# A change to a kernel

A Trainium2 kernel in raw Bass for eight cores. Each change is traced through the code before it is run; then its result is given, and at the end why.

## The inputs

From the reference program:

~~~python
D_MODEL = 1024
BATCH = 4
SEQ = 4096
DEPTH = 1
N_META = 16
CONV_WIDTH = D_MODEL
CONV_KERNEL = 31
POOL_WIDTH = D_MODEL
POOL_WINDOWS = (2, 4, 8, 16)
N_POOL_GROUPS = len(POOL_WINDOWS)
POOL_GROUP_DIM = POOL_WIDTH // N_POOL_GROUPS
N_BRANCHES = 2
D_FF = int(math.ceil(8 * D_MODEL / 3 / 256) * 256)
D_IN = 2 * CONV_WIDTH + POOL_WIDTH + N_BRANCHES * D_MODEL
RMS_EPS = 1e-6
LN_EPS = 1e-5
kernel_name = "hybrid_conv_pool_gated_encoder_block"
def setup_inputs(seed: int = 0) -> dict:
    key = jax.random.key(seed)
    ks = jax.random.split(key, 24)
    f32 = jnp.float32
    L, D = DEPTH, D_MODEL
    def nrm(k, shape, fan_in):
        return jax.random.normal(k, shape, f32) * (fan_in ** -0.5)
    def gain(k, shape):
        return 1.0 + 0.05 * jax.random.normal(k, shape, f32)
    return {
        "x": jax.random.normal(ks[0], (BATCH, SEQ, D), f32),
        "meta_tokens": jax.random.normal(ks[1], (N_META, D), f32),
        "g_mix": gain(ks[2], (L, D)),
        "w_in": nrm(ks[3], (L, D, D_IN), D),
        "b_gate": 0.02 * jax.random.normal(ks[4], (L, N_BRANCHES * D), f32),
        "w_dw": nrm(ks[5], (L, CONV_KERNEL, CONV_WIDTH), CONV_KERNEL),
        "b_dw": 0.02 * jax.random.normal(ks[6], (L, CONV_WIDTH), f32),
        "ln_g": gain(ks[7], (L, CONV_WIDTH)),
        "ln_b": 0.02 * jax.random.normal(ks[8], (L, CONV_WIDTH), f32),
        "w_conv_out": nrm(ks[9], (L, CONV_WIDTH, D), CONV_WIDTH),
        "w_pool": nrm(ks[10], (L, N_POOL_GROUPS, POOL_GROUP_DIM, POOL_GROUP_DIM), POOL_GROUP_DIM),
        "pool_scale": gain(ks[11], (L, POOL_WIDTH)),
        "w_pool_out": nrm(ks[12], (L, POOL_WIDTH, D), POOL_WIDTH),
        "w_o": nrm(ks[13], (L, D, D), D),
        "g_ffn": gain(ks[14], (L, D)),
        "w_ffn_gate": nrm(ks[15], (L, D, D_FF), D),
        "w_ffn_up": nrm(ks[16], (L, D, D_FF), D),
        "w_ffn_down": nrm(ks[17], (L, D_FF, D), D_FF),
        "g_final": gain(ks[18], (D,)),
    }
~~~

## The kernel

This version passes the check below. Parts that the changes do not touch are left out, as marked.

~~~python
import collections
import numpy as np
import concourse.bass as bass
import concourse.mybir as mybir
from concourse.bass_utils import run_bass_kernel_spmd
F32 = mybir.dt.float32
BF16 = mybir.dt.bfloat16
ALU = mybir.AluOpType
AF = mybir.ActivationFunctionType
D = 1024
KC = 8
SEQ = 4096
BATCH = 4
NMETA = 16
DFF = 2816
NFC = DFF // 128
NCORES = 8
TOK = 2048
TT = 512
NB = TOK // TT
# ... lines 21 to 23 left out
EXT = NPC * PW
# ... lines 25 to 31 left out
NSLOT = 9
NZT = 21
PIECES = ((0, 256), (256, 256), (512, 256), (768, 416), (1184, 448), (1632, 448))
NX = len(PIECES)
RW = TOK // 2 + 12
# ... lines 37 to 42 stand in the diff
PC_COLS = 96
START = """q00 q01 q03 q02 a00 a01 a02 a03 S0 q11 n00 q10 n01 a10 q12 q13 a11 a12 t00 a13 t02 S1 t01 q23 n10 t03
q21 q22 n11 t04 q20 t12 a21 a20 t15 t05 a22 a23 t10 S2 q33 q30 q31 t11 q32 n20 t13 n21 a30 t14 t16 t06 t21 t22 t23
# ... lines 46 to 52 left out
class Plan:
    def __init__(self):
        self.order = []
# ... lines 56 to 67 left out
    def put(self, *name):
        self.order.append(name)
    def pump(self, n):
        for _ in range(n):
# ... lines 72 to 91 left out
    def weight_names(self):
        w = self.weights
        w += [f"pool{c}" for c in range(KC)]
        for c in range(KC):
            w += [f"val{c}", f"gate{c}"]
        w += ["gA0", "gA1", "gB0", "wpl0", "wpl1", "wpl2", "wpl3", "po0", "po1", "gB1"]
        w += [f"po{n}" for n in range(2, KC - 1)]
        w += ["gA2", "co0", "gB2", "co1"]
# ... lines 100 to 107 stand in the diff
            if self.nld < len(self.weights):
                self.put("ld", self.nld)
                self.nld += 1
    def release(self, *names):
        for n in names:
            self.freed.append(n)
            self.load()
# ... lines 115 to 187 left out
        self.ztile("po7")
# ... lines 189 to 251 left out
    def gate(self, n, c, b):
        self.ztile((n, c, b))
        self.put(n, c, b)
# ... lines 255 to 264 left out
    def fold(self, g):
# ... lines 266 to 268 left out
        if g < 3:
            self.release(f"wpl{g}", f"po{2 * g}", f"po{2 * g + 1}")
        else:
            self.zfree.append((self.z["po7"], ("fold", 3, 1, 1)))
# ... lines 273 to 318 stand in the diff
        k = name[0]
        if k == "t":
            return [(name, [f"pool{name[2]}"])]
# ... lines 322 to 329 left out
            return [(name, [f"wpl{g}", f"po{2 * g}", f"po{2 * g + 1}"])]
        if k == "lnst":
            return [(("lm", name[1]), []), (("lq", name[1]), [])]
# ... lines 333 to 339 stand in the diff
    def count(self):
        self.nth = {}
        kinds = collections.Counter()
        self.tile, self.bank, self.before, self.final = {}, {}, {}, {}
        had = {}
        ring = 0
        for name in self.order:
            kinds[name[0]] += 1
            self.nth[name] = kinds[name[0]]
            for key, weights in self.tiles_of(name):
# ... lines 350 to 356 stand in the diff
                had[ring % 6] = key
                ring += 1
# ... lines 359 to 366 left out
class Queue:
    def __init__(self, engine):
        self.engine = engine
        self.passed = {}
    def wait_ge(self, sem, value):
        if value > self.passed.get(id(sem), 0):
            self.passed[id(sem)] = value
            self.engine.wait_ge(sem, value)
def build_nc():
    nc = bass.Bass("TRN2", target_bir_lowering=False)
    plan = Plan()
    nth, tile, z = plan.nth, plan.tile, plan.z
    def din(name, shape, dt=F32):
        return nc.dram_tensor(name, list(shape), dt, kind="ExternalInput")
# ... lines 381 to 387 left out
    w_fg = din("w_ffn_gate", [NFC, 128, 1024])
    w_fu = din("w_ffn_up", [NFC, 128, 1024])
# ... lines 390 to 394 left out
    out_d = nc.dram_tensor("out", [NB, 128, KC * TT], F32, kind="ExternalOutput")
# ... lines 396 to 398 left out
    top = nc.sbuf_top
    cur = [(nc.sbuf_base + 63) // 64 * 64]
    def at(name, shape, dt, off):
        t = nc.alloc_sbuf_tensor_at(name, list(shape), dt, offset=off)
        assert off + int(np.prod(shape[1:])) * mybir.dt.size(dt) <= top, (name, off, top)
        return t
# ... lines 405 to 411 left out
    pc = alloc("pc_s", [128, PC_COLS], F32)
    ones = alloc("ones_s", [128, 128], F32)
    invc = alloc("invc_s", [128, 32], F32)
# ... lines 415 to 418 left out
    oA = reserve(KC * EXT * 2)
    oB = reserve(KC * EXT * 4)
    oM = reserve(KC * TOK * 2)
    oW = reserve(16384)
    oS = reserve(NSLOT * 2048)
    oZ = reserve(NZT * 2048)
# ... lines 425 to 437 left out
    pmask = at("pmask_s", [128, 128], F32, oW + 8192)
# ... lines 439 to 447 left out
    aT = [at(f"aT{i}", [128, 2, HE], BF16, oZ + 24064 + i * EXT * 2) for i in range(2)]
    s12 = [at(f"s{i + 1}", [128, S_W], F32, oZ + 32384 + i * S_W * 4) for i in range(2)]
    zt = [at(f"zt{i}", [128, TT], F32, oZ + i * 2048) for i in range(NZT)]
    po7 = at("po7t", [128, 1024], BF16, oZ + z["po7"] * 2048)
# ... lines 452 to 472 stand in the diff
    d_rep = [sem(f"d_rep{i}") for i in range(6)]
    d_rg = [[sem(f"d_rg{h}_{c}") for c in range(KC)] for h in range(2)]
    d_xr = [sem(f"d_xr{b}") for b in range(NB)]
# ... lines 476 to 490 stand in the diff
    def par(ap):
        return ap.rearrange("p (e x) -> p e x", e=2)
    def alt(ap):
        return ap.rearrange("p (x e) -> p e x", e=2)
    def w(name, k):
        return (po7 if name == "po7" else slot[plan.slot[name]])[:, k * 128:(k + 1) * 128]
    def wps(g, km):
        return slot[plan.slot[f"wpl{g}"]][:, km * 512:km * 512 + 256]
    def bank(key):
        if key in (("lm", 0), ("lq", 0)):
            return ps[6 if key[0] == "lm" else 7]
        return ps[plan.bank[key]]
# ... lines 503 to 524 left out
    def far(h):
        return [g for g in range(NG) if (g % 3 if h else g % 2)]
# ... lines 527 to 534 stand in the diff
            return a_psb, nth[key]
        if k == "gt":
            return a_sg, nth[("vg",) + key[1:]]
# ... lines 538 to 547 left out
        if k == "fold":
            return (v_weff, (nth[key] + 1) // 2) if key[3] else (a_weff, (nth[key] + 1) // 2)
        if k == "lm":
            return a_ln, 4
        if k == "lq":
# ... lines 553 to 558 stand in the diff
            return v_f, nth[("gu",) + key[1:]]
        if k == "fd":
            return v_h2, nth[key]
# ... lines 562 to 579 left out
    def tensor(e):
        q = Queue(e)
        def empty(key):
            if plan.before[key] is not None:
                s, v = freed(plan.before[key])
                q.wait_ge(s, v)
        def loaded(name):
            if name == "po7":
                q.wait_ge(d_po7, 16)
            else:
                q.wait_ge(d_slot[plan.slot[name]], plan.loads[name])
# ... lines 591 to 599 left out
        for t in plan.order:
# ... lines 601 to 658 left out
            elif k == "lnst":
                h = t[1]
                tok = slice(h * TT, (h + 1) * TT)
# ... lines 662 to 667 left out
            elif k == "fold":
# ... lines 669 to 671 left out
                q.wait_ge(g_wps, 2 * (g + 1))
# ... lines 673 to 676 left out
            elif k == "wo":
# ... lines 678 to 680 left out
                def pair(i):
                    q.wait_ge(v_merge, 2 * nth["C", i, b])
                    return w(f"wo{c}", i), mrg[i][b]
                chain_of(bank(t)[:], pair)
            elif k == "rs":
# ... lines 686 to 708 stand in the diff
                n = t[1]
                m = FD_PARTS[n][2]
                if n < 4:
                    q.wait_ge(v_sumo, sumo(n, 7))
# ... lines 713 to 727 stand in the diff
        def act(out, in_, func, bias=None, scale=1.0):
            if bias is None:
                return e.activation(out=out, in_=in_, func=func, scale=scale)
            return e.activation(out=out, in_=in_, func=func, scale=scale, bias=bias)
        q.wait_ge(v_const, 3)
        act(warm[:], e_rms, AF.Ln, bias=e_rms)
        for t in plan.order:
            k = t[0]
            if k == "q":
                _, p, h = t
                if p > 0 or h < 2:
                    o, n = PIECES[p]
                    q.wait_ge(d_x[p], 16)
                    act(sqx[:, 2 * h:2 * h + 2, o:o + n], xb[p][:, 2 * h:2 * h + 2, :], AF.Square).then_inc(a_sqx, 1)
            elif k == "S":
                p = t[1]
                st = ps[6][:, 0:PIECES[p][1]]
# ... lines 745 to 761 left out
            elif k == "cv":
                _, g, h = t
                tok = slice(h * TT, (h + 1) * TT)
# ... lines 765 to 771 left out
            elif k in "AB":
# ... lines 773 to 777 left out
                col = c + (KC if k == "B" else 0)
# ... lines 779 to 782 left out
                    q.wait_ge(t_done, max(tile[t], tile["lq", 1]))
                    q.wait_ge(a_ln, 8)
                    act(weff[:, 2 * g + ki, 0:512], bank(t)[:], AF.Copy).then_inc(a_weff, 1)
            elif k == "lnst":
                h = t[1]
                tok = slice(h * TT, (h + 1) * TT)
                q.wait_ge(t_done, tile["lq", h])
                act(acc_q[:, tok], bank(("lm", h))[:], AF.Square).then_inc(a_ln, 1)
                act(zt[z["mean", h]][:], bank(("lm", h))[:], AF.Copy).then_inc(a_ln, 1)
            elif k == "lnr":
                h = t[1]
                tok = slice(h * TT, (h + 1) * TT)
# ... lines 795 to 798 left out
            elif k == "si":
                _, h, c = t
                q.wait_ge(v_ln, ln_at(h, 2 * c + 1))
                for g in (2 * c, 2 * c + 1):
                    act(actX[g][h], d_sb[g][:, h * TT:(h + 1) * TT], AF.Silu, bias=pc[:, PC_LNB + g:PC_LNB + g + 1],
                        scale=pc[:, PC_LNG + g:PC_LNG + g + 1]).then_inc(a_silu, 1)
            elif k == "wo":
                _, b, c = t
                q.wait_ge(v_h1, nth[t])
                if c == 0:
                    if b > 1:
                        q.wait_ge(t_done, tile["rs", b - 2])
                    out = ac1[b % 2]
                else:
                    if c > 3:
                        q.wait_ge(g_sumh, sumh(b, c - 3))
                    elif b > 0:
                        q.wait_ge(g_sumh, sumh(b - 1, {1: 7, 2: 5, 3: 6}[c]))
                    out = sq1[c % 3]
                act(out[:], h1b[b][:, c, :], AF.Square).then_inc(a_sqh, 1)
# ... lines 819 to 837 stand in the diff
                q.wait_ge(v_h2, nth[t])
# ... lines 839 to 851 stand in the diff
                m = FD_PARTS[n][2]
                q.wait_ge(t_done, tile[t])
                if n < 4:
                    if n > 0:
                        q.wait_ge(d_r[0], 16 * n)
                    act(rq[0][:, 0:m // 4], ps[6][:, 0:m // 4], AF.Ln, bias=e_rms).then_inc(a_rso, 1)
                    q.wait_ge(a_rso, 2 * n + 1)
# ... lines 859 to 868 stand in the diff
                    m = FD_PARTS[n][2]
                    q.wait_ge(d_r[1], 16 * (n + 1))
                    if n > 0:
                        q.wait_ge(v_out, KC * n)
                    act(ps[7][:, 0:m], rb[:, 0:m], AF.Copy).then_inc(a_take, 1)
    def vector(e):
        q = Queue(e)
        def tt(out, a, b, op):
            return e.tensor_tensor(out=out, in0=a, in1=b, op=op)
        def stt(out, a, s, b, op0, op1):
            return e.scalar_tensor_tensor(out=out, in0=a, scalar=s, in1=b, op0=op0, op1=op1)
        e.memset(ones[:], 1.0 / D).then_inc(v_const, 1)
        e.memset(eps[:, 0:1], RMS_EPS).then_inc(v_const, 1)
        e.memset(eps[:, 1:2], LN_EPS).then_inc(v_const, 1)
# ... lines 883 to 918 left out
        for t in plan.order:
# ... lines 920 to 974 left out
            elif k == "lnst":
                h = t[1]
                tok = slice(h * TT, (h + 1) * TT)
                q.wait_ge(t_done, tile["lq", h])
# ... lines 979 to 1003 left out
                    q.wait_ge(t_done, max(tile[t], tile["lq", 1]))
# ... lines 1005 to 1013 left out
            elif k == "C":
                _, c, b = t
                za, zb = zt[z["A", c, b]][:], zt[z["B", c, b]][:]
                q.wait_ge(t_done, tile[t])
                q.wait_ge(a_tanh, TANH["A", c, b])
                stt(za, za, 1.0, bank(t)[:], ALU.add, ALU.mult).then_inc(v_merge, 1)
                q.wait_ge(v_pool, nth["P", c, b])
                q.wait_ge(v_merge, 2 * nth[t] - 1)
                tt(mrg[c][b], za, zb, ALU.add).then_inc(v_merge, 1)
            elif k == "wo":
                _, b, c = t
                h = h1b[b][:, c, :]
                q.wait_ge(t_done, tile[t])
                q.wait_ge(d_xr[b], 16)
                stt(h, bank(t)[:], 0.5, h, ALU.mult, ALU.add).then_inc(v_h1, 1)
            elif k == "vn":
# ... lines 1030 to 1045 stand in the diff
                x = h2b[b % 3][:, c, o:o + m]
                q.wait_ge(t_done, tile[t])
# ... lines 1048 to 1062 stand in the diff
    def gpsimd(e):
        q = Queue(e)
        source = {}
        for c in range(KC):
            source |= {f"pool{c}": w_in.ap()[16 + c], f"val{c}": w_in.ap()[c], f"gate{c}": w_in.ap()[8 + c],
                       f"gA{c}": w_in.ap()[24 + c], f"gB{c}": w_in.ap()[32 + c], f"po{c}": w_po.ap()[c],
# ... lines 1069 to 1076 stand in the diff
                p = t[1]
                if p:
                    o, n = PIECES[p]
                    e.dma_start(out=xb[p][:].rearrange("p k t -> p (k t)"),
                                in_=xp_d.ap()[:, KC * o:KC * (o + n)]).then_inc(d_x[p], 16)
            elif k == "ld":
                name = plan.weights[t[1]]
                s = plan.slot[name]
                if t[1] >= NSLOT:
                    q.wait_ge(t_done, plan.final[plan.freed[t[1] - NSLOT]])
                    q.wait_ge(d_slot[s], plan.loads[name] - 16)
                e.dma_start(out=(slotf if name[:3] == "wpl" else slot)[s][:], in_=source[name]).then_inc(d_slot[s], 16)
# ... lines 1089 to 1111 left out
            elif k == "po7":
                q.wait_ge(v_acc, 30)
                e.dma_start(out=po7[:], in_=w_po.ap()[7]).then_inc(d_po7, 16)
            elif k == "sub":
                _, h, g = t
                d = d_sb[g][:, h * TT:(h + 1) * TT]
                q.wait_ge(a_ln, 2 * h + 2)
                e.tensor_tensor(out=d, in0=d, in1=zt[z["mean", h]][:], op=ALU.subtract).then_inc(g_sub, 1)
            elif k == "xr":
                b = t[1]
                if b == 0:
                    q.wait_ge(t_done, tile["P", 7, 3])
                    e.dma_start(out=h1b[0][:].rearrange("p k t -> p (k t)"), in_=xr_d.ap()[0]).then_inc(d_xr[0], 16)
            elif k == "wo":
                _, b, c = t
                if c > 0:
                    a = ac1[b % 2][:]
# ... lines 1129 to 1139 stand in the diff
        e.dma_start(out=xb[0][:].rearrange("p k t -> p (k t)"), in_=xp_d.ap()[:, 0:KC * PIECES[0][1]]).then_inc(d_x[0], 16)
        e.dma_start(out=pc[:], in_=pc_d.ap()).then_inc(d_pc, 16)
        e.dma_start(out=invc[:], in_=ic_d.ap()).then_inc(d_invc, 16)
        for t in plan.order:
            k = t[0]
            if k == "setup":
                q.wait_ge(v_u, KC * NX)
                e.dma_start(out=pmask[:], in_=pm_d.ap()).then_inc(d_pmask, 16)
            elif k == "im":
# ... lines 1149 to 1151 left out
                if c == 1:
                    q.wait_ge(v_win, max(windows(6), windows(7)))
# ... lines 1154 to 1165 left out
            elif k == "si":
                _, h, c = t
                q.wait_ge(a_silu, 2 * nth[t])
# ... lines 1169 to 1171 left out
            elif k == "xr":
                b = t[1]
                if b == 1:
                    q.wait_ge(d_slot[plan.slot["wo7"]], plan.loads["wo7"])
                if b:
                    q.wait_ge(t_done, tile["P", 7, 3])
                    if b == 2:
                        q.wait_ge(v_merge, 2 * nth["C", 7, 3])
                    e.dma_start(out=h1b[b][:].rearrange("p k t -> p (k t)"), in_=xr_d.ap()[b]).then_inc(d_xr[b], 16)
# ... lines 1181 to 1194 stand in the diff
                m = FD_PARTS[n][2]
                if n < 4:
                    q.wait_ge(a_rso, 2 * n + 2)
                    e.dma_start(out=r_d.ap()[n:n + 1, 0:m].rearrange("o (j m) -> (o j) m", j=4),
                                in_=rq[1][0::32, 0:m // 4]).then_inc(d_r[0], 16)
                    q.wait_ge(d_r[0], 16 * (n + 1))
                    if n > 0:
                        q.wait_ge(a_take, n)
                    e.dma_start(out=rb[:, 0:m], in_=bass.AP(r_d, n * TT, [[0, 128], [1, m]])).then_inc(d_r[1], 16)
            elif k == "on":
                n = t[1]
# ... lines 1206 to 1218 stand in the diff
        block.vector(vector)
        block.gpsimd(gpsimd)
        block.sync(sync)
# ... lines 1222 to 1225 left out
def _host_inputs(inputs):
# ... lines 1227 to 1233 left out
    pc = np.zeros((128, PC_COLS), f32)
    bg = arr("b_gate")
    for col, v in ((PC_BGA, bg[:D]), (PC_BGB, bg[D:]), (PC_PSC, arr("pool_scale")), (PC_GMIX, arr("g_mix")),
                   (PC_GFFN, arr("g_ffn")), (PC_GFIN, np.asarray(inputs["g_final"], f32))):
        pc[:, col:col + 8] = fm(v)
    for col, v in ((PC_BDW, arr("b_dw")), (PC_LNG, arr("ln_g")), (PC_LNB, arr("ln_b"))):
# ... lines 1240 to 1247 left out
    pmask = np.zeros((128, 128), f32)
# ... lines 1249 to 1265 left out
    for core in range(NCORES):
# ... lines 1267 to 1273 left out
        invc = np.zeros((128, 32), f32)
# ... lines 1275 to 1303 left out
    for core in range(NCORES):
# ... lines 1305 to 1307 left out
~~~

## The check

Each version is built for the chip and then run in the instruction-level simulator with its race detector on. The run must end, and the outputs must be finite and agree with the reference within bounds. A version can fail by a data race, a semaphore race, a deadlock, NaN or inf, wrong values, a read of memory that it has not written, or a refusal by the build. The simulator fills memory that was never written with NaN and refuses most reads of bytes that still belong to an earlier tile.

## Change 1, to the kernel above

~~~diff
--- before.py
+++ after.py
@@ -37,6 +37,12 @@
 RWP = 1040
 HALVES = ((0, 1024), (1024, 1024))
 S_W = 1040
+NJP = NFC // 2
+PRODUCTS = ("M3", "M2", "M1", "M6", "M5", "M4", "M7")
+PBANK = {"M3": 0, "M5": 0, "M2": 1, "M4": 1, "M1": 2, "M7": 2, "M6": 3}
+BLOCK = {0: (0, 1), 1: (1, 0), 2: (0, 0), 3: (1, 1)}
+ADDED = ("M5", "M4", "M7")
+SUMS = ("M2", "M1", "M6", "M5", "M7")
 FD_PARTS = ((0, 0, TT), (1, 0, TT), (2, 0, TT), (3, 0, 256), (3, 256, 256))
 (PC_BGA, PC_BGB, PC_PSC, PC_GMIX, PC_GFFN, PC_GFIN) = range(0, 48, 8)
 PC_BDW, PC_LNG, PC_LNB = 48, 64, 80
@@ -100,8 +106,6 @@
         for c in range(3, KC):
             w += [f"gA{c}", f"gB{c}", f"co{c - 1}"]
         w += ["co7"] + [f"wo{c}" for c in range(KC)]
-        for j in range(NFC):
-            w += [f"fg{j}", f"fu{j}"]
         self.nld = 0
     def load(self, n=1):
         for _ in range(n):
@@ -273,46 +277,82 @@
             self.release("wpl3", "po6")
         self.pump(2)
     def stage_ffn(self):
+        self.put("lg", 0)
         for b in range(NB):
             for c in range(KC):
                 self.put("wo", b, c)
-                if b == NB - 1:
-                    self.release(f"wo{c}")
-                if b > 1:
-                    self.put("vn", b - 2, c)
-                if c == KC - 1 and b > 0:
+                if b in (1, 2) and 0 < c < 6:
+                    self.put("sm", 0, "gu"[b - 1], SUMS[c - 1])
+                if b > 0 and c == 2:
                     self.put("rs", b - 1)
+                if b > 0 and c > 3:
+                    self.put("vn", b - 1, 2 * c - 8)
+                    self.put("vn", b - 1, 2 * c - 7)
+            if b == 1:
+                self.put("vs", 0, "M4")
+            if b == 2:
+                self.put("vs", 0, "M3")
+                self.put("vs", 0, "M1")
+        self.put("lg", 1)
+        for jp in range(NJP):
+            if jp + 2 < NJP:
+                self.put("lg", jp + 2)
+            if jp + 1 < NJP:
+                for kind in "gu":
+                    for m in SUMS:
+                        self.put("sm", jp + 1, kind, m)
+            if jp == NJP - 2:
+                self.put("wfd", 0)
+            if jp == 0:
+                self.put("gu", 0, 0)
+                self.put("rs", 3)
+                self.put("vs", 1, "M4")
+                for c in range(3):
+                    self.put("vn", 3, c)
+                self.put("gu", 0, 1)
+                for c in range(3, 7):
+                    self.put("vn", 3, c)
+                self.put("gu", 1, 0)
+                self.put("vn", 3, 7)
+                self.put("vs", 1, "M3")
+                self.put("vs", 1, "M1")
+                self.put("gu", 1, 1)
+                self.put("vs", 1, "M6")
+                self.put("vs", 1, "M7")
+                self.put("st", "g", 0, 1)
+                self.put("vs", 0, "M6")
+                self.put("vs", 0, "M7")
+                self.put("st", "u", 0, 1)
+                continue
+            for i in range(2):
+                self.put("st", "g", jp, i)
+                self.put("st", "u", jp, i)
+                if jp == NJP - 1 and i == 0:
+                    for c in range(1, 6):
+                        self.put("wfd", c)
+        self.put("h2", 0)
+        self.put("h2", 1)
+        self.put("wfd", 6)
+        self.put("wfd", 7)
         for c in range(KC):
-            self.put("vn", 2, c)
-        for j in range(2):
-            for b in range(2):
-                self.put("gu", j, b)
-        self.put("rs", 3)
-        for c in range(KC):
-            self.put("vn", 3, c)
-        self.put("gu", 0, 2)
-        self.put("gu", 1, 2)
-        self.put("gu", 0, 3)
-        self.release("fg0", "fu0")
-        self.put("gu", 1, 3)
-        self.release("fg1", "fu1")
-        for j in range(2, NFC):
-            for b in range(NB):
-                self.put("gu", j, b)
-            self.release(f"fg{j}", f"fu{j}")
-            if j < 2 + KC:
-                self.put("wfd", j - 2)
-        for b in range(3):
-            self.put("h2", b)
-        for n in range(len(FD_PARTS)):
+            self.put("fd", 0, c)
+            self.put("fd", 1, c)
+            if c == 4:
+                self.put("h2", 2)
+        for n in range(2, len(FD_PARTS)):
             for c in range(KC):
                 self.put("fd", n, c)
-                if c == 1 and n > 0:
+                if n == 2:
+                    if c in (1, 3):
+                        self.put("sp", c // 2)
+                    if c in (3, 5):
+                        self.put("on", c // 2 - 1)
+                    if c == 3:
+                        self.put("h2", 3)
+                elif c == 1:
                     self.put("sp", n - 1)
-                if c == (4 if n == 4 else 3) and n > 0:
+                elif c == n:
                     self.put("on", n - 1)
-                    if n == 1:
-                        self.put("h2", 3)
         self.put("sp", 4)
         self.put("on", 4)
     def tiles_of(self, name):
@@ -333,7 +373,9 @@
         if k == "wo":
             return [(name, [f"wo{name[2]}"])]
         if k == "gu":
-            return [(("fg",) + name[1:], [f"fg{name[1]}"]), (("fu",) + name[1:], [f"fu{name[1]}"])]
+            return [(("fg",) + name[1:], []), (("fu",) + name[1:], [])]
+        if k == "st":
+            return [(name + (m,), []) for m in PRODUCTS]
         if k in ("S", "cv", "P", "rs", "fd", "sp"):
             return [(name, [])]
         return []
@@ -350,7 +392,14 @@
                 self.tile[key] = len(self.tile) + 1
                 for w in weights:
                     self.final[w] = self.tile[key]
-                if key[0] in ("S", "rs", "sp") or key in (("lm", 0), ("lq", 0)):
+                if key[0] in ("S", "sp") or key in (("lm", 0), ("lq", 0)):
+                    continue
+                if key[0] in ("rs", "st"):
+                    b = 6 if key[0] == "rs" else 4 * (key[1] == "u") + PBANK[key[4]]
+                    self.bank[key] = b
+                    if key[-1] not in ("M5", "M4", "M7"):
+                        self.before[key] = had.get(b)
+                    had[b] = key
                     continue
                 self.bank[key] = ring % 6
                 self.before[key] = had.get(ring % 6)
@@ -452,21 +501,33 @@
     h1b = [at(f"h1b{i}", [128, KC, TT], F32, o) for i, o in enumerate((oM, oM + 16384, oZ + 16384, oW))]
     sq1 = [at(f"sq1_{i}", [128, TT], F32, oZ + i * 2048) for i in range(3)]
     ac1 = [at(f"ac1_{i}", [128, TT], F32, oZ + 6144 + i * 2048) for i in range(2)]
-    sgf = [at(f"sgf{i}", [128, TT], F32, oZ + 10240 + i * 2048) for i in range(3)]
-    vT = at("vT", [128, KC, TOK], BF16, oA)
-    foff = [oM + i * 4096 for i in range(8)] + [oW + i * 4096 for i in range(4)] + \
-           [oB + i * 4096 for i in range(10)]
+    rsd = at("rsd", [128, TT], F32, oZ + 14336)
+    voff = [{m: oA + 4096 * n for n, m in enumerate(("M2", "M7", "M6", "M5", "M1", "M3", "M4"))},
+            {"M2": oM, "M7": oM + 4096} | {m: oB + 8192 + 4096 * n for n, m in enumerate(("M6", "M5", "M1", "M3", "M4"))}]
+    vf = [{m: at(f"v{i}{m}", [128, 4, TT], BF16, o) for m, o in voff[i].items()} for i in range(2)]
+    vb = [[[vf[i]["M2"], vf[i]["M6"]], [vf[i]["M7"], vf[i]["M5"]]] for i in range(2)]
+    raw = [[at(f"fw{r}_{n}", [128, 1024], BF16, o) for n, o in enumerate(offs)] for r, offs in enumerate((
+        (oA + 28672, oA + 30720, oZ + 10240, oZ + 12288), [oS + 2048 * n for n in range(4)],
+        [oS + 2048 * n for n in range(4, 8)]))]
+    wsum = [{k: {m: at(f"ws{r}{k}{m}", [128, 512], BF16, o + 5120 * (k == "u") + 1024 * n) for n, m in enumerate(SUMS)}
+             for k in "gu"} for r, o in enumerate((oZ + 32768, oZ))]
+    sgf = [at(f"sgf{i}", [128, TT], F32, oM + 8192 + i * 2048) for i in range(4)]
+    c_m3, c_e, c_m1, c_12 = (at(n, [128, TT], F32, oM + 24576 + i * 2048) for i, n in enumerate(("c_m3", "c_e", "c_m1", "c_12")))
+    foff = [oM + 16384, oM + 20480, oB, oB + 4096] + [oB + 28672 + i * 4096 for i in range(9)] + \
+           [oZ + 16384 + i * 4096 for i in range(4)] + [oW + i * 4096 for i in range(4)] + [oA + 28672]
     fT = [at(f"fT{j}", [128, TOK], BF16, foff[j]) for j in range(NFC)]
     FDB = NFC * 128 * 2
-    fdoff = [oB + 40960 + i * FDB for i in range(4)] + [oZ + 16384 + i * FDB for i in range(4)]
-    rq = [at(f"rq{i}", [128, 128], F32, oZ + 38912 + i * 512) for i in range(2)]
-    rb = at("rb", [128, TT], F32, oZ + 38912 + 1024)
+    fdoff = [oS + 8192] + [oA + i * FDB for i in range(5)] + [oM + 24576, oZ + 32768]
     wfd = [at(f"wfd{c}", [128, NFC, 128], BF16, fdoff[c]) for c in range(KC)]
-    h2b = [at(f"h2b{i}", [128, KC, TT], F32, o) for i, o in enumerate((oA, oA + 16384, oS))]
+    rb = at("rb", [128, TT], F32, oZ + 32768 + FDB)
+    rq = [at(f"rq{i}", [128, 128], F32, oZ + 32768 + FDB + 2048 + i * 512) for i in range(2)]
+    sqo = [at(f"sqo{i}", [128, TT], F32, oS + i * 2048) for i in range(3)]
+    aco = [at(f"aco{i}", [128, TT], F32, oS + 8192 + FDB + i * 2048) for i in range(2)]
+    h2b = [at(f"h2b{i}", [128, KC, TT], F32, o) for i, o in enumerate((oM, oB + 8192, oZ))]
     ps = [nc.alloc_psum_tensor(f"ps{i}", [128, 512], F32) for i in range(8)]
     sem = nc.alloc_semaphore
     d_x = [sem(f"d_x{i}") for i in range(NX)]
-    d_pc, d_invc, d_pmask, d_po7, d_out = (sem(f"d_{n}") for n in ("pc", "invc", "pmask", "po7", "out"))
+    d_pc, d_invc, d_pmask, d_po7 = (sem(f"d_{n}") for n in ("pc", "invc", "pmask", "po7"))
     d_slot = [sem(f"d_slot{i}") for i in range(NSLOT)]
     d_cw = [sem(f"d_cw{i}") for i in range(4)]
     d_ad = [sem(f"d_ad{i}") for i in range(4)]
@@ -476,15 +537,17 @@
     d_h1 = [sem(f"d_h1{b}") for b in range(NB)]
     d_fd = [sem(f"d_fd{c}") for c in range(KC)]
     d_h2 = [sem(f"d_h2{i}") for i in range(3)]
+    d_fw = [[sem(f"d_fw{r}_{n}") for n in range(4)] for r in range(3)]
+    d_out = [sem(f"d_out{n}") for n in range(len(FD_PARTS))]
     d_r = [sem("d_rstore"), sem("d_rload")]
     t_done = sem("t_done")
-    a_sqx, a_rstd, a_psb, a_sg, a_conv, a_tanh, a_ln, a_silu, a_weff, a_sqh, a_rsh, a_gate, a_sqo, a_rso, a_take = (
+    a_sqx, a_rstd, a_psb, a_sg, a_conv, a_tanh, a_ln, a_silu, a_weff, a_sqh, a_rsh, a_gate, a_sqo, a_rso, a_take, a_copy = (
         sem(f"a_{n}") for n in ("sqx", "rstd", "psb", "sg", "conv", "tanh", "ln", "silu", "weff", "sqh", "rsh", "gate",
-                                "sqo", "rso", "take"))
-    v_const, v_sqx, v_u, v_hb, v_win, v_a, v_acc, v_ln, v_weff, v_pool, v_merge, v_h1, v_v, v_f, v_h2, v_sumo, v_out = (
+                                "sqo", "rso", "take", "copy"))
+    v_const, v_sqx, v_u, v_hb, v_win, v_a, v_acc, v_ln, v_weff, v_pool, v_merge, v_h1, v_v, v_f, v_h2, v_sumo, v_out, v_vs, v_st = (
         sem(f"v_{n}") for n in ("const", "sqx", "u", "hb", "win", "a", "acc", "ln", "weff", "pool", "merge", "h1", "v",
-                                "f", "h2", "sumo", "out"))
-    g_sub, g_wps, g_sumh = (sem(f"g_{n}") for n in ("sub", "wps", "sumh"))
+                                "f", "h2", "sumo", "out", "vs", "st"))
+    g_sub, g_wps, g_sumh, g_ws = (sem(f"g_{n}") for n in ("sub", "wps", "sumh", "ws"))
     e_rms, e_ln = eps[:, 0:1], eps[:, 1:2]
     def pcc(col, c):
         return pc[:, col + c:col + c + 1]
@@ -527,8 +590,20 @@
     LN_ALL = max(ln_at(1, g) for g in range(NG))
     def sumh(b, c):
         return 7 * b + c
+    SUMO = {}
+    for t in plan.order:
+        if t[0] == "fd":
+            SUMO[nth[t]] = SUMO.get(nth[t] - 1, 0) + (t[2] > 0 and t[1:] != (4, KC - 1))
     def sumo(n, c):
-        return 7 * n + c
+        return SUMO[nth["fd", n, c]]
+    GROUP = {}
+    for t in plan.order:
+        if t[0] == "st":
+            GROUP[t] = len([x for x in GROUP if x[1] == t[1]])
+    def gated(t, block):
+        return 4 + 4 * GROUP[t] + ((0, 1), (1, 1), (1, 0), (0, 0)).index(block) + 1
+    def product(t, block):
+        return 4 + 4 * GROUP[t] + ((1, 1), (0, 1), (1, 0), (0, 0)).index(block) + 1
     def freed(key):
         k = key[0]
         if k == "t":
@@ -553,6 +628,11 @@
             return v_ln, 2
         if k == "wo":
             return v_h1, nth[key]
+        if k == "rs":
+            return a_rsh, 2 * nth[key]
+        if k == "st":
+            block = BLOCK[PBANK[key[4]]]
+            return (a_gate, gated(key[:4], block)) if key[1] == "g" else (v_f, product(key[:4], block))
         if k == "fg":
             return a_gate, nth[("gu",) + key[1:]]
         if k == "fu":
@@ -686,23 +766,52 @@
                 n = t[1]
                 q.wait_ge(g_sumh, sumh(n, 7))
                 q.wait_ge(v_ln, LN_ALL)
-                q.wait_ge(a_rsh, max(2 * n - 1, 0))
+                q.wait_ge(a_rsh, 2 * n)
                 chain(ps[6][:], [(ones[:], ac1[n % 2][:])])
             elif k == "gu":
                 _, j, b = t
-                tok = slice(b * TT, (b + 1) * TT)
-                for key, name in ((("fg", j, b), f"fg{j}"), (("fu", j, b), f"fu{j}")):
-                    loaded(name)
+                for key, n in ((("fg", j, b), j), (("fu", j, b), 2 + j)):
+                    q.wait_ge(d_fw[0][n], 16)
                     empty(key)
                     def pair(i):
-                        q.wait_ge(v_v, KC * b + i + 1)
-                        return w(name, i), vT[:, i, tok]
+                        q.wait_ge(v_v, nth["vn", b, i])
+                        return raw[0][n][:, i * 128:(i + 1) * 128], vb[0][i // 4][b][:, i % 4, :]
                     chain_of(bank(key)[:], pair)
+            elif k == "st":
+                _, kind, jp, i = t
+                n = 2 * (kind == "u")
+                turn = 3 * (nth[t] - 1)
+                for m in PRODUCTS:
+                    if m in ("M3", "M4"):
+                        r = m == "M4"
+                        q.wait_ge(d_fw[jp % 3][n + r], 16 * (jp // 3 + 1))
+                        wt = raw[jp % 3][n + r][:, 512 * r:512 * r + 512]
+                    else:
+                        q.wait_ge(g_ws, nth["sm", jp, kind, m])
+                        wt = wsum[jp % 2][kind][m][:]
+                    if m in ("M2", "M5"):
+                        q.wait_ge(v_v, max(nth["vn", 2 * i + (m == "M5"), x] for x in range(KC)))
+                    else:
+                        q.wait_ge(v_vs, nth["vs", i, m])
+                    if m == "M5":
+                        q.wait_ge(a_copy, turn + 1)
+                    elif m == "M4":
+                        q.wait_ge(v_st, 5 * (nth[t] - 1) + 1)
+                    elif m == "M7":
+                        q.wait_ge(a_copy, turn + 2)
+                    else:
+                        empty(t + (m,))
+                    out = bank(t + (m,))[:]
+                    for x in range(4):
+                        mm = e.matmul(out, lhsT=wt[:, x * 128:(x + 1) * 128], rhs=vf[i][m][:, x, :],
+                                      start=x == 0 and m not in ADDED, stop=x == 3,
+                                      skip_group_check=m in ADDED)
+                    mm.then_inc(t_done, 1)
             elif k == "fd":
                 _, n, c = t
                 b, o, m = FD_PARTS[n]
                 q.wait_ge(d_fd[c], 16)
-                q.wait_ge(v_f, nth["gu", NFC - 1, b])
+                q.wait_ge(v_f, 4 * NFC)
                 empty(t)
                 chain(bank(t)[:, 0:m], [(wfd[c][:, j, :], fT[j][:, b * TT + o:b * TT + o + m]) for j in range(NFC)])
             elif k == "sp":
@@ -713,15 +822,15 @@
                     q.wait_ge(a_rso, max(2 * n - 1, 0))
                     for j in range(4):
                         i = e.matmul(ps[6][32 * j:32 * j + 32, 0:m // 4], lhsT=ones[:, 0:32],
-                                     rhs=ac1[n % 2][:, j * m // 4:(j + 1) * m // 4], start=True, stop=True,
+                                     rhs=aco[n % 2][:, j * m // 4:(j + 1) * m // 4], start=True, stop=True,
                                      tile_position=(0, 32 * j))
                     i.then_inc(t_done, 1)
                 else:
                     q.wait_ge(a_rso, 2 * n - 1)
                     q.wait_ge(v_sumo, sumo(n, 6))
-                    e.matmul(ps[6][:, 0:m], lhsT=ones[:], rhs=ac1[n % 2][:, 0:m], start=True, stop=False)
+                    e.matmul(ps[6][:, 0:m], lhsT=ones[:], rhs=aco[n % 2][:, 0:m], start=True, stop=False)
                     q.wait_ge(a_sqo, KC * len(FD_PARTS))
-                    e.matmul(ps[6][:, 0:m], lhsT=ones[:], rhs=sq1[(KC - 1) % 3][:, 0:m], start=False,
+                    e.matmul(ps[6][:, 0:m], lhsT=ones[:], rhs=sqo[(KC * len(FD_PARTS) - 1) % 3][:, 0:m], start=False,
                              stop=True).then_inc(t_done, 1)
     def scalar(e):
         q = Queue(e)
@@ -819,19 +928,38 @@
             elif k == "rs":
                 n = t[1]
                 q.wait_ge(t_done, tile[t])
-                q.wait_ge(g_sumh, sumh(min(n + 1, NB - 1), 6))
-                act(sq1[0][:], ps[6][:], AF.Ln, bias=e_rms).then_inc(a_rsh, 1)
+                act(ps[6][:], ps[6][:], AF.Ln, bias=e_rms).then_inc(a_rsh, 1)
                 q.wait_ge(a_rsh, 2 * n + 1)
                 if n > 0:
-                    q.wait_ge(v_v, KC * n)
-                act(ps[7][:], sq1[0][:], AF.Exp, scale=-0.5).then_inc(a_rsh, 1)
+                    q.wait_ge(v_v, nth["vn", n - 1, KC - 1])
+                act(rsd[:], ps[6][:], AF.Exp, scale=-0.5).then_inc(a_rsh, 1)
             elif k == "gu":
                 _, j, b = t
                 key = ("fg", j, b)
                 q.wait_ge(t_done, tile[key])
-                if nth[t] > 3:
-                    q.wait_ge(v_f, nth[t] - 3)
-                act(sgf[(nth[t] - 1) % 3][:], bank(key)[:], AF.Silu).then_inc(a_gate, 1)
+                q.wait_ge(d_h1[0], 16)
+                act(sgf[nth[t] - 1][:], bank(key)[:], AF.Silu).then_inc(a_gate, 1)
+            elif k == "st":
+                n = nth[t] - 1
+                base = 4 * (t[1] == "u")
+                q.wait_ge(d_h1[1], 16)
+                q.wait_ge(t_done, tile[t + ("M3",)])
+                q.wait_ge(v_st, 5 * n)
+                act(c_m3[:], ps[base][:], AF.Copy).then_inc(a_copy, 1)
+                q.wait_ge(v_st, 5 * n + 2)
+                act(c_m1[:], ps[base + 2][:], AF.Copy).then_inc(a_copy, 1)
+                q.wait_ge(t_done, tile[t + ("M5",)])
+                act(c_12[:], ps[base][:], AF.Copy).then_inc(a_copy, 1)
+                if t[1] == "g":
+                    for block, b in (((0, 1), 0), ((1, 1), 3), ((1, 0), 1), ((0, 0), 2)):
+                        if b == 3:
+                            q.wait_ge(v_st, 5 * n + 3)
+                        elif b == 1:
+                            q.wait_ge(t_done, tile[t + ("M4",)])
+                        elif b == 2:
+                            q.wait_ge(v_st, 5 * n + 5)
+                        q.wait_ge(v_f, product(t, block) - 4)
+                        act(sgf[b][:], ps[b][:], AF.Silu).then_inc(a_gate, 1)
             elif k == "fd":
                 _, n, c = t
                 b, o, m = FD_PARTS[n]
@@ -839,13 +967,11 @@
                 if c == 0:
                     if n > 1:
                         q.wait_ge(t_done, tile["sp", n - 2])
-                    out = ac1[n % 2]
+                    out = aco[n % 2]
                 else:
-                    if c > 3:
-                        q.wait_ge(v_sumo, sumo(n, c - 3))
-                    elif n > 0:
-                        q.wait_ge(v_sumo, sumo(n - 1, {1: 7, 2: 5, 3: 6}[c]))
-                    out = sq1[c % 3]
+                    if nth[t] > 3:
+                        q.wait_ge(v_sumo, SUMO[nth[t] - 3])
+                    out = sqo[(nth[t] - 1) % 3]
                 act(out[:, 0:m], h2b[b % 3][:, c, o:o + m], AF.Square).then_inc(a_sqo, 1)
             elif k == "sp":
                 n = t[1]
@@ -859,10 +985,10 @@
                     act(rq[1][:, 0:m // 4], rq[0][:, 0:m // 4], AF.Exp, scale=-0.5).then_inc(a_rso, 1)
                 else:
                     q.wait_ge(v_sumo, sumo(n, 6))
-                    act(sq1[0][:, 0:m], ps[6][:, 0:m], AF.Ln, bias=e_rms).then_inc(a_rso, 1)
+                    act(sqo[1][:, 0:m], ps[6][:, 0:m], AF.Ln, bias=e_rms).then_inc(a_rso, 1)
                     q.wait_ge(a_rso, 2 * n + 1)
                     q.wait_ge(v_out, KC * n)
-                    act(ps[7][:, 0:m], sq1[0][:, 0:m], AF.Exp, scale=-0.5).then_inc(a_take, 1)
+                    act(ps[7][:, 0:m], sqo[1][:, 0:m], AF.Exp, scale=-0.5).then_inc(a_take, 1)
             elif k == "on":
                 n = t[1]
                 if n < 4:
@@ -1030,16 +1156,70 @@
                 _, b, c = t
                 q.wait_ge(a_rsh, 2 * (b + 1))
                 q.wait_ge(v_h1, nth["wo", b, c])
-                stt(vT[:, c, b * TT:(b + 1) * TT], h1b[b][:, c, :], pcc(PC_GFFN, c), ps[7][:], ALU.mult,
+                if b == 2:
+                    q.wait_ge(d_h1[0], 16)
+                elif b == 3:
+                    q.wait_ge(t_done, tile["wo", 3, KC - 1])
+                stt(vb[b // 2][c // 4][b % 2][:, c % 4, :], h1b[b][:, c, :], pcc(PC_GFFN, c), rsd[:], ALU.mult,
                     ALU.mult).then_inc(v_v, 1)
+            elif k == "vs":
+                _, i, m = t
+                (b11, b12), (b21, b22) = vb[i]
+                a, b, op = {"M1": (b11, b22, ALU.add), "M3": (b12, b22, ALU.subtract), "M4": (b21, b11, ALU.subtract),
+                            "M6": (b12, b11, ALU.add), "M7": (b21, b22, ALU.add)}[m]
+                q.wait_ge(v_v, nth["vn", 2 * i + (m != "M4"), KC - 1])
+                if m in ("M6", "M7"):
+                    q.wait_ge(v_vs, nth["vs", i, "M3" if m == "M6" else "M4"])
+                    if i == 0:
+                        q.wait_ge(t_done, tile["fu", 1, 1])
+                elif i == 1:
+                    q.wait_ge(t_done, tile["wo", 3, KC - 1])
+                tt(vf[i][m][:], a[:], b[:], op).then_inc(v_vs, 1)
             elif k == "gu":
                 _, j, b = t
                 key = ("fu", j, b)
                 q.wait_ge(t_done, tile[key])
                 q.wait_ge(a_gate, nth[t])
-                if j < 12:
-                    q.wait_ge(d_h1[(0, 1, 3)[j // 4]], 16)
-                tt(fT[j][:, b * TT:(b + 1) * TT], bank(key)[:], sgf[(nth[t] - 1) % 3][:], ALU.mult).then_inc(v_f, 1)
+                q.wait_ge(d_h1[1], 16)
+                tt(fT[j][:, b * TT:(b + 1) * TT], bank(key)[:], sgf[nth[t] - 1][:], ALU.mult).then_inc(v_f, 1)
+            elif k == "st":
+                _, kind, jp, i = t
+                n = 5 * (nth[t] - 1)
+                base = 4 * (kind == "u")
+                p12, p21, p11, p22 = (ps[base + x][:] for x in range(4))
+                def gate(bk, row, col):
+                    j = 2 * jp + row
+                    o = (2 * i + col) * TT
+                    g = ("st", "g", jp, i)
+                    q.wait_ge(a_gate, gated(g, (row, col)))
+                    if 13 <= j < NFC - 1:
+                        q.wait_ge(d_h1[2 if j < 17 else 3], 16)
+                    tt(fT[j][:, o:o + TT], ps[4 + bk][:], sgf[bk][:], ALU.mult).then_inc(v_f, 1)
+                q.wait_ge(a_copy, 3 * (nth[t] - 1) + 1)
+                q.wait_ge(t_done, tile[t + ("M2",)])
+                tt(c_e[:], c_m3[:], p21, ALU.subtract).then_inc(v_st, 1)
+                q.wait_ge(t_done, tile[t + ("M1",)])
+                q.wait_ge(v_st, n + 1)
+                tt(p11, p11, c_e[:], ALU.add).then_inc(v_st, 1)
+                q.wait_ge(a_copy, 3 * (nth[t] - 1) + 2)
+                q.wait_ge(t_done, tile[t + ("M6",)])
+                tt(p22, p22, c_m1[:], ALU.add).then_inc(v_st, 1)
+                if kind == "u":
+                    q.wait_ge(v_st, n + 3)
+                    gate(3, 1, 1)
+                    q.wait_ge(t_done, tile[t + ("M5",)])
+                    gate(0, 0, 1)
+                q.wait_ge(a_copy, 3 * (nth[t] - 1) + 3)
+                q.wait_ge(t_done, tile[t + ("M4",)])
+                tt(c_m3[:], p21, c_12[:], ALU.subtract).then_inc(v_st, 1)
+                if kind == "u":
+                    gate(1, 1, 0)
+                q.wait_ge(t_done, tile[t + ("M7",)])
+                q.wait_ge(v_st, n + 4)
+                tt(p11, p11, c_m3[:], ALU.add).then_inc(v_st, 1)
+                if kind == "u":
+                    q.wait_ge(v_st, n + 5)
+                    gate(2, 0, 0)
             elif k == "fd":
                 _, n, c = t
                 b, o, m = FD_PARTS[n]
@@ -1048,15 +1228,16 @@
                 q.wait_ge(d_h2[b % 3], 16 * (b // 3 + 1))
                 tt(x, bank(t)[:, 0:m], x, ALU.add).then_inc(v_h2, 1)
                 if c > 0 and (n, c) != (4, KC - 1):
-                    a = ac1[n % 2][:, 0:m]
+                    a = aco[n % 2][:, 0:m]
                     q.wait_ge(a_sqo, nth[t])
-                    q.wait_ge(v_sumo, sumo(n, c - 1))
-                    tt(a, a, sq1[c % 3][:, 0:m], ALU.add).then_inc(v_sumo, 1)
+                    if c > 1:
+                        q.wait_ge(v_sumo, sumo(n, c - 1))
+                    tt(a, a, sqo[(nth[t] - 1) % 3][:, 0:m], ALU.add).then_inc(v_sumo, 1)
             elif k == "on":
                 n = t[1]
                 b, o, m = FD_PARTS[n]
                 q.wait_ge(a_take, n + 1)
-                q.wait_ge(v_h2, KC * (n + 1))
+                q.wait_ge(v_h2, nth["fd", n, KC - 1])
                 for c in range(KC):
                     x = h2b[b % 3][:, c, o:o + m]
                     stt(x, x, pcc(PC_GFIN, c), ps[7][:, 0:m], ALU.mult, ALU.mult).then_inc(v_out, 1)
@@ -1069,8 +1250,6 @@
                        f"co{c}": w_co.ap()[c], f"wo{c}": w_o.ap()[c]}
         for g in range(4):
             source[f"wpl{g}"] = w_pl.ap()[g]
-        for j in range(NFC):
-            source |= {f"fg{j}": w_fg.ap()[j], f"fu{j}": w_fu.ap()[j]}
         for t in plan.order:
             k = t[0]
             if k == "x":
@@ -1129,11 +1308,42 @@
                     q.wait_ge(a_sqh, nth[t])
                     q.wait_ge(g_sumh, sumh(b, c - 1))
                     e.tensor_tensor(out=a, in0=a, in1=sq1[c % 3][:], op=ALU.add).then_inc(g_sumh, 1)
+            elif k == "lg":
+                jp = t[1]
+                if jp == 0:
+                    q.wait_ge(t_done, tile["B", 7, 3])
+                    q.wait_ge(v_merge, 2 * nth["C", 7, 3])
+                elif jp < 3:
+                    q.wait_ge(t_done, tile["wo", 3, KC - 1])
+                else:
+                    q.wait_ge(t_done, tile["st", "u", jp - 3, 1, "M7"])
+                for n in range(4):
+                    q.wait_ge(d_fw[jp % 3][n], 16 * (jp // 3))
+                    e.dma_start(out=raw[jp % 3][n][:], in_=(w_fu if n > 1 else w_fg).ap()[2 * jp + n % 2]).then_inc(
+                        d_fw[jp % 3][n], 16)
+            elif k == "sm":
+                _, jp, kind, m = t
+                n = 2 * (kind == "u")
+                top, low = raw[jp % 3][n], raw[jp % 3][n + 1]
+                a11, a12, a21, a22 = top[:, 0:512], top[:, 512:1024], low[:, 0:512], low[:, 512:1024]
+                a, b, op = {"M2": (a21, a22, ALU.add), "M1": (a11, a22, ALU.add), "M6": (a21, a11, ALU.subtract),
+                            "M5": (a11, a12, ALU.add), "M7": (a12, a22, ALU.subtract)}[m]
+                q.wait_ge(d_fw[jp % 3][n], 16 * (jp // 3 + 1))
+                q.wait_ge(d_fw[jp % 3][n + 1], 16 * (jp // 3 + 1))
+                if jp == 1:
+                    q.wait_ge(a_rsh, 2 * NB)
+                elif jp > 1:
+                    q.wait_ge(t_done, tile["st", kind, jp - 2, 1, "M7"])
+                e.tensor_tensor(out=wsum[jp % 2][kind][m][:], in0=a, in1=b, op=op).then_inc(g_ws, 1)
             elif k == "wfd":
                 c = t[1]
-                q.wait_ge(t_done, tile["wo", NB - 1, KC - 1])
-                if c > 3:
-                    q.wait_ge(d_h1[2], 16)
+                if c == 0:
+                    q.wait_ge(t_done, tile["st", "u", NJP - 3, 1, "M7"])
+                elif c < 6:
+                    q.wait_ge(t_done, tile["st", "u", NJP - 1, 0, "M7"])
+                else:
+                    q.wait_ge(t_done, tile["st", "u", NJP - 1, 1, "M7"])
+                    q.wait_ge(v_f, 4 * NFC)
                 e.dma_start(out=wfd[c][:].rearrange("p j m -> p (j m)"), in_=w_fd.ap()[c]).then_inc(d_fd[c], 16)
     def sync(e):
         q = Queue(e)
@@ -1181,14 +1391,15 @@
             elif k == "vn":
                 _, b, c = t
                 if c == KC - 1:
-                    q.wait_ge(v_v, KC * (b + 1))
+                    q.wait_ge(v_v, nth[t])
                     e.dma_start(out=h1_d.ap()[b], in_=h1b[b][:].rearrange("p k t -> p (k t)")).then_inc(d_h1[b], 16)
             elif k == "h2":
                 b = t[1]
                 q.wait_ge(d_h1[b], 16)
-                q.wait_ge(t_done, tile["fu", NFC - 1, 3])
+                q.wait_ge(t_done, tile["st", "u", NJP - 1, 1, "M7"])
+                q.wait_ge(v_f, 4 * NFC)
                 if b == 3:
-                    q.wait_ge(d_out, 16)
+                    q.wait_ge(d_out[0], 16)
                 e.dma_start(out=h2b[b % 3][:].rearrange("p k t -> p (k t)"), in_=h1_d.ap()[b]).then_inc(d_h2[b % 3], 16)
             elif k == "sp":
                 n = t[1]
@@ -1206,13 +1417,14 @@
                 b, o, m = FD_PARTS[n]
                 if m == TT:
                     q.wait_ge(v_out, KC * (n + 1))
-                    e.dma_start(out=out_d.ap()[b], in_=h2b[b % 3][:].rearrange("p k t -> p (k t)")).then_inc(d_out, 16)
+                    e.dma_start(out=out_d.ap()[b], in_=h2b[b % 3][:].rearrange("p k t -> p (k t)")).then_inc(d_out[n], 16)
                 else:
                     for c in range(0, KC, 2):
                         q.wait_ge(v_out, KC * n + c + 2)
                         e.dma_start(out=out_d.ap()[b].rearrange("p (k t) -> p k t", k=KC)[:, c:c + 2, o:o + m],
-                                    in_=h2b[b % 3][:, c:c + 2, o:o + m]).then_inc(d_out, 16)
-        q.wait_ge(d_out, 16 * (3 + 2 * 4))
+                                    in_=h2b[b % 3][:, c:c + 2, o:o + m]).then_inc(d_out[n], 16)
+        for n, (b, o, m) in enumerate(FD_PARTS):
+            q.wait_ge(d_out[n], 16 if m == TT else 64)
     with nc.Block() as block:
         block.tensor(tensor)
         block.scalar(scalar)
~~~

### Trace

1. Hunks in order.
 - Constants: Strassen tables `PRODUCTS`, `PBANK`, `BLOCK`, `ADDED`, `SUMS`.
 - Plan: fg/fu leave the slot stream. New items are `lg` (raw weight load), `sm` (weight sums), `vs` (activation sums) and `st` (seven products). `wfd`, `h2`, `fd`, `sp` and `on` are reordered.
 - `count`: `rs` is pinned to bank 6, `st` to banks 0-3 (gate) and 4-7 (up).
 - Layout: `vf`, `raw`, `wsum`, `sgf`, `c_*`, `rsd`, `fT`, `wfd`, `rb`, `rq`, `sqo`, `aco` and `h2b` move or are new.
 - Semaphores: `d_fw`, `d_out[n]`, `a_copy`, `v_vs`, `v_st`, `g_ws`, and the `SUMO`/`GROUP` counts.
 - Engines: new bodies for these items on all five queues.

2. Algebra. `vb` gives b11=M2, b12=M6, b21=M7, b22=M5. The `sm` pairs and `vs` pairs are the standard Strassen operands. M3 uses `raw[n][:,0:512]` (A11); M4 uses `raw[n+1][:,512:1024]` (A22).
 - Bank 0 ends as M3+M5, bank 1 as M2+M4.
 - Bank 2 becomes M1+M3-M2, M7 adds to it, then M2+M4-M3-M5 is added: M1+M4-M5+M7.
 - Bank 3 is M6+(M1+M3-M2).
 - These match `BLOCK` {0:(0,1), 1:(1,0), 2:(0,0), 3:(1,1)}.

3. Does M7 really add onto a VectorE-written bank? M1 ran with `start=x == 0`, which sets the bits. The Trainium skill's PSUM page states that VectorE writes leave `has_written` alone, so a later matmul without the start flag accumulates. `skip_group_check` covers the closed group.

4. Operand rules. `tt(p11, p11, c_e)`, `tt(c_e, c_m3, p21)` and the gate product each have one PSUM input. `sm` on GpSimd touches SBUF only. All are legal.

5. Counts. `gu` gives 4 to `a_gate` and 4 to `v_f`. The `st` groups number 1 + 10*2 = 21, so `v_f` ends at 4+84 = 88 = `4 * NFC`. Scalar silu order (0,1),(1,1),(1,0),(0,0) equals `gated`; vector order (1,1),(0,1),(1,0),(0,0) equals `product`.

6. Is `sgf` reused too early? Group 0, block (1,1) waits for `product-4` = 1, while `sgf[3]` is read by the fourth `gu` (v_f 4). The same silu also has `q.wait_ge(v_st, 5 * n + 3)`, and those vector operations follow the fourth `gu` on a strictly FIFO engine. Later groups wait for the previous product on the same block.

7. The c buffers. `c_m3` is rewritten by scalar after `v_st 5n`, when the fifth operation has read it. `c_m1` waits for 5n+2 and `c_12` follows it, past the previous readers. Vector read-after-write is guarded: n+1 before using `c_e`, n+4 before using the new `c_m3`, n+3 before `gate(3,...)`.

8. Bank release. Gate bank 1 is released by `a_gate` alone, though vector also reads it in `c_m3 = p21 - c_12`. Can the next M2 overtake? The up group comes between on PE, and its M5 waits for `a_copy` turn+1. Scalar gives that only after `v_st 5n`, so the vector read is finished. Bank 4 has a second reader, scalar's `c_12`; the next gate group's M5 wait on a later `a_copy` covers it. For `fd`, `v_f` 88 covers everything.

9. Two readers at once. Bank 1 is read by scalar silu and by vector `c_m3` after the same `t_done` M4. Bank 4 is read by scalar `c_12` and vector `gate(0,0,1)` after the same M5. Nothing orders either pair. The Trainium skill's PSUM page says read against read on one bank and quadrant also collides on hardware. Neither access writes, so no data hazard exists; whether the detector counts read pairs is not shown. This risk remains open.

10. Layout, activations. `h1b[0]` is at oM; `vf[1]` M2/M7 and `sgf` overlay it. `vn` with b=2 waits `d_h1[0]`, and scalar `gu` does too. `fT` 0,1 and `c_*` overlay `h1b[1]`, covered by `d_h1[1]`. `fT` 13-16 and 17-20 overlay `h1b[2]` and `h1b[3]`, covered by `13 <= j < NFC - 1`. `vf[1]` in oB waits for `tile["wo", 3, KC - 1]`; oB+8192+5*4096 ends where `fT4` begins.

11. Layout, weights. `raw[0]` in oA ends at 32768. `fT21` overlays it at jp 10, when set 1 is in use and jp 9 has left PE. `raw[1]`/`raw[2]` in oS load after the last `wo`. `wsum[1]` overlays `sq1`/`ac1`; `sm` jp 1 waits `a_rsh` 8, and rs 3 has then read `ac1[1]`. `wsum[0]` ends at oZ+43008 = 21*2048 exactly. Its first write follows the `lg 0` waits on B 7 3 and the last merge; the earlier users of those zt tiles are partly left out.

12. Reloads. `lg 3` at jp 1 waits for st u 0 1 M7, later on PE than every `gu` read; PE's `g_ws` waits cover gpsimd's reads too. `sm` jp 3 waits for jp 1's M7. The per-tile `d_fw` has one DMA in flight at a time, so no partial count can satisfy it.

13. In-place `vs`. M6 overwrites b12 after M3, and M7 overwrites b21 after M4, by `v_vs`; for i=0 both also wait for `fu 1 1`, the last direct reader. M1 reads b11 and b22, which are never overwritten.

14. Deadlock at jp 0. PE: gu00, rs3, gu01, gu10, gu11, st. Scalar: gu00, rs3, gu01. Vector: gu00, vs, vn 3 0-2, gu01. Each wait points to an earlier item. Gpsimd's `a_rsh` 8 needs, of gpsimd's own work, only what it already issued, such as the wo sums and `lg 0`. In a group, M5 needs copy 1, M4 the first vector operation, M7 copy 2: no cycle.

15. Tail. `wfd[1..5]` end at oA+28160 and wait for st u 10 0 M7, after the last `vf[0]` read. `wfd[0]` (raw[2]) waits for jp 8; `wfd[6]`, `wfd[7]` and `h2` wait for 88. `sqo` waits for `SUMO[nth-3]`, its previous reader. The final fd, nth 40, writes `sqo[0]`, which PE reads; Ln uses `sqo[1]` after `sumo(4,6)`. Scalar's fd (2,0) waits for sp 0, which PE reaches after fd (2,1), and that needs only older releases. On sync, sp 1 waits for `a_take` 1, which scalar's on 0 gives from sp 0's load. `h2` 3 follows on 0 and `d_out[0]`. The last two outputs wait for 64.

16. Weighing. No certain fault was found. The riskiest new access is M7 accumulating onto vector-written bank 2, closed by `q.wait_ge(a_copy, turn + 2)`. The unordered read pairs of step 9 are the main residual, with bf16 Strassen sums a smaller one. The forecast is a pass.

Verdict before the run: it passes the check (chance of passing: 72 in 100).

### Result

The version failed with a data race.

~~~text
PsumBankConflict: PSUM bank conflict (core 0): Activation READ(ps1) and the earlier DVE READ(ps1) both use PSUM bank 1, partitions 0-31, and nothing orders them: the earlier instruction is DVE instruction #446 and engine Activation is only synchronized with DVE instructions through #445.
Prior Instruction I-8591 : DVE TensorTensor out=[dt.float32@c_m3_213_set:[[512, 128], [1, 512]]] in=[dt.float32@ps1_set:[[512, 128], [1, 512]], dt.float32@c_12_216_set:[[512, 128], [1, 512]]] op=AluOpType.subtract  update:S[v_st]++1
Current Instruction I-7008 : ACT Activation out=[dt.float32@sgf1_210_set:[[512, 128], [1, 512]]] in=[dt.float32@ps1_set:[[512, 128], [1, 512]], 0, 1, 0] func=ActivationFunctionType.Silu  update:S[a_gate]++1
~~~

## Trying a fix

Step 9 of the trace found this. `Activation READ(ps1)` is the Silu of gate block (1,0) into `sgf1`; DVE #446 is `c_m3 = p21 - c_12` on the same bank, and both wait only for M4. Its second pair, `c_12` against `gate(0, 0, 1)` on bank 4, has the same slip, so each needs a wait.

~~~diff
--- before.py
+++ after.py
@@ -956,5 +956,5 @@
                             q.wait_ge(v_st, 5 * n + 3)
                         elif b == 1:
-                            q.wait_ge(t_done, tile[t + ("M4",)])
+                            q.wait_ge(v_st, 5 * n + 4)
                         elif b == 2:
                             q.wait_ge(v_st, 5 * n + 5)
@@ -1208,5 +1208,5 @@
                     q.wait_ge(v_st, n + 3)
                     gate(3, 1, 1)
-                    q.wait_ge(t_done, tile[t + ("M5",)])
+                    q.wait_ge(a_copy, 3 * (nth[t] - 1) + 3)
                     gate(0, 0, 1)
                 q.wait_ge(a_copy, 3 * (nth[t] - 1) + 3)
~~~

The Silu now follows the fourth vector operation, which itself waited for M4; the bank 4 product follows the third copy, which itself waited for M5. Neither awaited operation needs the one now held, so no cycle forms, and no count or address changes. The other shared banks already alternate through `v_st`, `a_copy` or M7. What remains is a fault in the later layout or tail that this early stop hid, or the error of the bf16 sums. Chance of passing: 84 in 100.

The patched version passed the check.

The run confirms that both waits together satisfy the detector; neither hunk was tested alone, and the patched version was not run on a chip. The patch cures by ordering the two reads on each bank. The cause's "both wait only for M4" is too narrow: the subtract also waits for `a_copy`, `3 * (nth[t] - 1) + 3`, and the Silu also for `v_f`. No other printed place shows this slip.

## Why change 1 failed

Two engines may not access one PSUM bank and quadrant at once, reads against reads included. The rule comes from the message and from the Trainium skill's PSUM page, which measured wrong data and error 1004 when such reads overlap. Before the change, ScalarE read only the `fg` bank of a `gu` item and VectorE only the `fu` bank. Here one completion releases both readers, so a chip is exposed too.

The trace in hindsight. Step 9 went wrong. It found both pairs and wrote "Nothing orders either pair", then "Neither access writes, so no data hazard exists; whether the detector counts read pairs is not shown". The first half is false by the page that the step cites: overlapping ScalarE and VectorE reads of one bank and quadrant raise the error and mostly return wrong data. The second half was a fair open question, since the check's list does not name a PSUM bank conflict; the result settles it, and the version is failed for a data race.

The printed lines sufficed to decide: the Silus for b = 3 and b = 2 wait for `v_st` 5n+3 and 5n+5, while the one for b = 1 has no wait that covers the subtract between them.

Step 16 then called these pairs a residual and named M7's accumulation as the riskiest access. With both pairs unordered, and the cited page calling such reads a collision, the forecast should have been a failure. Step 8's release argument holds on a recount: the up group's `a_copy` turn+1 comes after `v_st` has counted the gate group's five operations. The patched version orders both pairs of step 9 and passes with M7's accumulation and the bf16 sums unchanged.

To carry over. When a change lets ScalarE and VectorE both access one PSUM bank and quadrant, check that each pair of their accesses is ordered by a wait, or by a chain of waits, that leads from the completion of one to the start of the other, two reads included; a shared wait on the matmul's completion orders neither.
